# A change to a kernel

A Trainium2 kernel in raw Bass. Each change is traced through the code before it is run; then its result is given, and at the end why.

## The inputs

From the reference program:

~~~python
D_MODEL = 1024
BATCH = 1
SEQ = 256
DEPTH = 2
HEAD_DIM = 64
N_HEADS = D_MODEL // HEAD_DIM
D_FF = 4 * D_MODEL
DECAY_LORA = 64
AAA_LORA = 64
GATE_LORA = 160
N_SHIFT_MIX = 6
BLOCK_Q = 128
N_A_LAYERS = DEPTH // 2
N_B_LAYERS = DEPTH - N_A_LAYERS
NORM_EPS = 1e-6
GN_EPS = 64e-5
N_MIXERS = 2
NEG = -1e30
D_FF_2 = 4 * D_MODEL
RET_HEADS = 4
RET_DK = D_MODEL // RET_HEADS
RET_DV = 2 * RET_DK
RET_CHUNK = 128
RET_THETA = 10000.0
RET_IN = 2 * RET_HEADS * RET_DK + 2 * RET_HEADS * RET_DV
MOBA_HEADS = 8
MOBA_DH = D_MODEL // MOBA_HEADS
MOBA_BLOCK = 256
MOBA_TOPK = 3
MOBA_QCHUNK = 8
ROPE_THETA = 500000.0
ROPE_DIM = MOBA_DH // 4
MOBA_IN = 3 * MOBA_HEADS * MOBA_DH
_drawn_inputs = setup_inputs
def setup_inputs(seed=0):
    out = dict(first_inputs(seed))
    for name, value in second_inputs(seed + 1).items():
        if name != "x":
            out[name + "_2"] = value
    return out
def setup_inputs(seed=0):
    import zlib
    import numpy as np
    out = dict(_drawn_inputs(seed))
    spreads = {}
    factors = {'rwkv_w1': 8.0,
     'rwkv_w2': 8.0,
     'rwkv_a0': 2.977,
     'rwkv_a1': 3.052,
     'rwkv_a2': 3.171,
     'rwkv_k_k': 4.025,
     'rwkv_lnx_w': 2.787,
     'rwkv_lnx_b': 5.155,
     'kv_norm_g': 2.99,
     'k_norm_g': 5.84,
     'attn_norm_g': 5.918,
     'q_norm_g': 6.089,
     'ln_mlp_post_1_2': 2.787,
     'ln_mix_post_1_2': 2.904}
    for name, (base, spread) in spreads.items():
        noise = np.random.default_rng([zlib.crc32(name.encode()), seed]).standard_normal(out[name].shape)
        drawn = base * np.exp(spread * noise) if base else spread * noise
        out[name] = __import__('jax').numpy.asarray(drawn.astype(out[name].dtype))
    for name, factor in factors.items():
        out[name] = (out[name] * factor).astype(out[name].dtype)
    return out
~~~

## The kernel

This version passes the check below. Parts that the changes do not touch are left out, as marked.

~~~python
from contextlib import ExitStack
import numpy as np
import concourse.bass as bass
from concourse import mybir
F32 = mybir.dt.float32
F32R = mybir.dt.float32r
ACT = mybir.ActivationFunctionType
ALU = mybir.AluOpType
AXX = mybir.AxisListType.X
P = 128
D = 1024
T = 256
FF = 4096
MT = T // P
KT = D // P
# ... lines 16 to 18 left out
HD = 64
# ... lines 20 to 51 left out
U0, CHUNK0, READ_COUNT, UNITS = plan()
# ... lines 53 to 56 left out
TURNS = [("rwkv", "rwkv_norm_g", 8, True, 0), ("rwo", None, 8, False, 0), ("mlp0", "mlp_norm_g0", 8, True, 0),
# ... lines 58 to 62 left out
def turn_counts():
    turned, split, normed, b, s, n = [], [], [], 0, 0, 0
    for name, _, kt, norm, _ in TURNS:
# ... lines 66 to 117 left out
    for rows, sign in ((ROPE_1, 1.0), (ROPE_2, -1.0)):
# ... lines 119 to 121 left out
def build(nc, a, out):
    with ExitStack() as ctx:
        def sb(name, shape, dt=F32):
            return ctx.enter_context(nc.sbuf_tensor(name, shape, dt))
        def sem(name):
            return ctx.enter_context(nc.semaphore(name))
# ... lines 128 to 143 left out
        psum = [ctx.enter_context(nc.psum_tensor(f"bank{i}", [P, 512], F32)) for i in range(8)]
        def at(off, *dims):
# ... lines 146 to 151 left out
            return v.rearrange(f"p ({' '.join(names)}) -> p {' '.join(names)}", **dict(zip(names, dims)))
# ... lines 153 to 183 left out
        rT, kT, V, G = at(14592, KT, T), at(16640, KT, T), at(18688, MT, D), at(20736, MT, D)
# ... lines 185 to 191 left out
        AR = at(4128, KT * 2, 2, P)
        BE = aT
        Y = at(0, MT, D)
        MB, TI_, TT_ = (at(10496 + 1024 * i, 2, 2, 4, HD) for i in (0, 2, 3))
        CORNER, JOIN = (at(11520 + 512 * i, KT, HD) for i in range(2))
        PM = [at(1024, 2, 2, 4, HD), at(8240, 2, 2, 4, HD)]
        MBM = [[at(23296, 2, 2, 4, HD), at(0, 2, 2, 4, HD)], [at(1024, 2, 2, 4, HD), at(9264, 2, 2, 4, HD)]]
        HALF_BANK, INVERSE_BANK, STEP_BANK, JOIN_BANK = ((4, 5), (6, 7)), (0, 1), (4, 6), (5, 7)
        TOP, LOW = slice(0, HD), slice(HD, P)
        FIRST_KEYS = [MBM[0][0], PM[1]]
# ... lines 202 to 208 left out
        SR = [at(16128 + 256 * l, 256) for l in range(2)]
# ... lines 210 to 235 left out
        raw_landed = [sem(f"raw_landed{i}") for i in range(RAW_RING)]
        hi_done, lo_done, unit_used = sem("hi_done"), sem("lo_done"), sem("unit_used")
        acc_read = {"act": sem("acc_read_act"), "dve": sem("acc_read_dve")}
        spread_in, odd_read = sem("spread_in"), sem("odd_read")
        x_in = [sem(f"x_in{i}") for i in range(4)]
        ident_in, const_in, vecs_in, lora_in = sem("ident_in"), sem("const_in"), sem("vecs_in"), sem("lora_in")
        lnrow_in, fox_in, ret_in, moba_in = sem("lnrow_in"), sem("fox_in"), sem("ret_in"), sem("moba_in")
        post_in, out_done = sem("post_in"), sem("out_done")
        ss_done, ms_done, sd_done, rstd_done, xn_ready = (sem(n) for n in (
            "ss_done", "ms_done", "sd_done", "rstd_done", "xn_ready"))
        xn_act = sem("xn_act")
        turned, turned_hi, turned_lo, hT_ready = sem("turned"), sem("turned_hi"), sem("turned_lo"), sem("hT_ready")
        residual, eps_ready = sem("residual"), sem("eps_ready")
        row_ready, half_done = sem("row_ready"), sem("half_done")
        first_columns = sem("first_columns")
        differences, rate_weighted = sem("differences"), sem("rate_weighted")
        pss_done, pms_done, psd_done, ptmp_done = (sem(n) for n in (
            "pss_done", "pms_done", "psd_done", "ptmp_done"))
        up_done, up_low, up_sum, square_done, h_hi, h_lo = (sem(n) for n in (
            "up_done", "up_low", "up_sum", "square_done", "h_hi", "h_lo"))
        dve_step, pool_step = sem("dve_step"), sem("pool_step")
        first_mixed, first_hi, first_lo, mixed, mix_hi, mix_lo, lora1, lora1_act, lora2, lora2_read = (sem(n) for n in (
            "first_mixed", "first_hi", "first_lo", "mixed", "mix_hi", "mix_lo", "lora1", "lora1_act", "lora2", "lora2_read"))
        lw_ready, centred, exps_ready, sq_ready, sums_ready, sums_ms, sums_sd, rn_ready, rn_spread, spread_read = (
            sem(n) for n in ("lw_ready", "centred", "exps_ready", "sq_ready", "sums_ready", "sums_ms", "sums_sd",
                             "rn_ready", "rn_spread", "spread_read"))
        bonus_prod, bonus_sum, bonus_read, prepared, rho_ready, scale_ready = (sem(n) for n in (
            "bonus_prod", "bonus_sum", "bonus_read", "prepared", "rho_ready", "scale_ready"))
        pair_prod, pair_masked, half_prod, half_ready, inv_prod, inv_doubled, step_prod, doubled, last_doubled = (sem(n) for n in (
            "pair_prod", "pair_masked", "half_prod", "half_ready", "inv_prod", "inv_doubled", "step_prod", "doubled",
            "last_doubled"))
        first_masked, level_masked, bonus_copied, bonus_turned = (sem(n) for n in (
            "first_masked", "level_masked", "bonus_copied", "bonus_turned"))
        beta_prod, beta_ready, turn_prod, ti_ready, tt_ready, corner_prod, corner_ready, p1_prod, p1_ready, \
            t12_prod, t12_ready, t22_ready = (sem(n) for n in (
                "beta_prod", "beta_ready", "turn_prod", "ti_ready", "tt_ready", "corner_prod",
                "corner_ready", "p1_prod", "p1_ready", "t12_prod", "t12_ready", "t22_ready"))
        rhs_prod, rhs_ready, sa_prod, sa_ready, y_prod, y_ready, keys_turned, keys_ready, state_prod, \
            state_ready = (sem(n) for n in (
# ... lines 275 to 281 stand in the diff
            "wf_hi", "wf_lo", "f_prod", "f_z", "f_abs", "f_ln", "negc_ready", "zeroed", "bias_in"))
        logits, masked, maxed, expd, e_turned, pt_ready, av_prod, att_out = (sem(n) for n in (
            "logits", "masked", "maxed", "expd", "e_turned", "pt_ready", "av_prod", "att_out"))
        rope_zeroed, roped = sem("rope_zeroed"), sem("roped")
        def rope_apart(v, h):
            return v.rearrange("p k (f g h e) -> p (k f) h g e", f=4, g=4, h=2)[:, :, h]
        def rope_halves(v, h):
            return v.rearrange("p k (f h g e) -> p (k f) h g e", f=4, g=4, h=2)[:, :, h]
        def rope_unit(u):
            return U0["mq"] <= u < U0["mv"]
        rotated, scores, decayed, ret_prod, ret_ss, ret_ms, ret_sd, ret_out = (sem(n) for n in (
# ... lines 293 to 297 left out
        def _(sp):
# ... lines 299 to 325 left out
            for name, kt, nn in GEMMS:
                if kt:
                    for i in range(nn * kt // UK):
# ... lines 329 to 331 left out
                        if name == "rwo" and i == 3:
                            sp.wait_ge(gate_ready, 4)
# ... lines 334 to 345 left out
        def _(act):
            done = [0]
            def hi_unit(u):
                act.wait_ge(raw_landed[u % RAW_RING], raw_full(u))
                for e in range(2):
                    ks = slice(e * UK // 2, (e + 1) * UK // 2)
                    if u >= SPLIT_RING:
                        act.wait_ge(unit_used, 2 * (u - SPLIT_RING) + e + 1)
                    high, full = whi[:, u % SPLIT_RING, ks], raw[:, u % RAW_RING, ks]
                    if rope_unit(u):
                        act.activation(rope_halves(high, 0), rope_apart(full, 0), ACT.Copy)
                        high, full = rope_halves(high, 1), rope_apart(full, 1)
                    act.activation(high, full, ACT.Copy).then_inc(hi_done, 1)
# ... lines 359 to 375 left out
            def norm_first():
# ... lines 377 to 383 left out
                for f in range(2):
                    s = slice(f * UN, (f + 1) * UN)
                    act.activation(XN[:, 1, s], X[:, 1, s], ACT.Copy, scale=norm_rstd[:, 1:2]).then_inc(xn_act, 1)
            def fetch(func, i=0):
                act.activation(small[:, i:i + 1], eps_col, func)
            def turn_hi(name, banks=None):
                i = TI[name]
                _, g, kt, _, half = TURNS[i]
                for b in banks or range(kt // 2):
# ... lines 393 to 396 left out
                    if g is None:
                        x = turn_slot(name, b)
                        act.activation(XH[:, x:x + 2], src, ACT.Copy).then_inc(turned_hi, 1)
                        continue
                    for j in range(2):
                        k = 2 * b + j
                        ins = act.activation(XH[:, half * KT + k], src[:, j], ACT.Copy, scale=gain(g, k))
                    ins.then_inc(turned_hi, 1)
            def read_chunk(name, n, put, ahead=False):
                g, kt = CHUNK0[name] + n, dict((q[0], q[1]) for q in GEMMS)[name]
                ue = U0[name] + (n + 1) * kt // UK
                hi_upto(ue + 1)
                act.wait_ge(unit_used, 2 * (ue))
                if ahead:
                    hi_upto(ue + 2)
                for j in range(2):
                    put(n, j, psum[(g % 2) * 2 + j]).then_inc(acc_read["act"], 1)
            def by_feature(dst):
                return lambda n, j, b: act.activation(
                    dst[:, 4 * n + 2 * j:4 * n + 2 * j + 2], b[:, :].rearrange("p (a t) -> p a t", a=2), ACT.Copy)
            def squared_and_scaled(dst, g):
                def put(n, j, b):
# ... lines 419 to 422 left out
                    for e in range(2):
                        ins = act.activation(dst[:, k + e], b[:, e * T:(e + 1) * T], ACT.Copy, scale=gain(g, k + e))
                    return ins
                return put
            def by_token_plain(dst):
                return lambda n, j, b: act.activation(dst[:, j, n * UN:(n + 1) * UN], b[:, :], ACT.Copy)
            def by_token(dst, func=ACT.Copy):
                return lambda n, j, b: act.activation(dst[:, j, n * UN:(n + 1) * UN], b[:, :], func,
                                                      scale=norm_rstd[:, j:j + 1])
            def mlp(i, after):
                b, name, t0 = U0[f"mlp{i}"], f"mlp{i}", 4 * MLP_STEPS * i
                def low_half(t):
                    if t % 4 < 3:
                        act.wait_ge(up_done, (t0 + t) // 4 * 3 + t % 4 + 1)
                    else:
                        act.wait_ge(unit_used, 2 * (b + (t - 3 if t > 3 else 2)))
                    if t0 + t >= 4:
                        act.wait_ge(up_sum, t0 + t - 3)
                    act.activation(UPL[:, t % 4], psum[up_bank(t)][:, T:2 * T], ACT.Copy).then_inc(up_low, 1)
                def hidden_hi(t):
                    act.wait_ge(square_done, t0 + t + 1)
                    act.activation(XH[:, KT + t % 8], HID[:, t % 4], ACT.Copy).then_inc(h_hi, 1)
# ... lines 445 to 466 left out
            def post_norm(i, u_of, bank0):
                order = squares_order(i)
                hi_upto(u_of(0) + 1)
                for q, (n, m) in enumerate(order):
# ... lines 471 to 475 left out
                    else:
                        act.wait_ge(unit_used, 2 * (u_of(n)))
# ... lines 478 to 504 left out
            def attention(a0, heads, L, E, PT, ring, name):
                for h in range(1, heads + 1):
                    if 2 <= h < heads:
                        head_exp(a0, h, L, E)
                    if h >= 1:
# ... lines 510 to 513 left out
                        act.activation(PT[:, g % ring], psum[probabilities_bank(g)][:, 0:384], ACT.Copy)\
# ... lines 515 to 519 left out
            def first_turned(b):
                act.wait_ge(turned, b + 1)
                for j in range(2):
                    k = 2 * b + j
                    ins = act.activation(hT[:, k], bank_kt(4 + b)[:, j], ACT.Copy, scale=gain("rwkv_norm_g", k))
                ins.then_inc(hT_ready, 1)
            def first_to_hi(b):
                act.wait_ge(first_mixed, b + 1)
                act.activation(XH[:, 2 * b:2 * b + 2], XM[0][:, 2 * b:2 * b + 2], ACT.Copy).then_inc(first_hi, 1)
# ... lines 529 to 536 left out
            def mix_to_hi(order, half):
                act.wait_ge(mixed, order)
                act.activation(XH[:, half * KT:(half + 1) * KT], XM[order % 2], ACT.Copy).then_inc(mix_hi, 1)
            hi_upto(3)
            act.wait_ge(differences, 4)
            for k in range(KT):
                ins = act.activation(XA[:, k], xxT[:, k], ACT.Copy, scale=gain("mu4", k))
            ins.then_inc(rate_weighted, 1)
            read_chunk("k", 0, by_feature(kT))
            hi_upto(4)
            mix_to_hi(2, 1)
            read_chunk("k", 1, by_feature(kT))
            hi_upto(6)
            act.wait_ge(lora1, 2)
            for q, (dst, func) in enumerate(((tw, ACT.Tanh), (ta, ACT.Copy))):
# ... lines 552 to 555 left out
            read_chunk("v", 0, by_token_plain(V))
# ... lines 557 to 571 left out
            act.activation(lwT, sT, ACT.Copy, scale=-float(np.exp(-0.5))).then_inc(lw_ready, 1)
# ... lines 573 to 585 left out
            read_chunk("v", 1, by_token_plain(V))
# ... lines 587 to 594 left out
            for b in range(4):
                act.wait_ge(lora2, 8 + b + 1)
                act.activation(G[:, b // 2, (b % 2) * UN:(b % 2 + 1) * UN], psum[4 + b][:, :], ACT.Copy)\
                    .then_inc(lora2_read, 1)
            act.wait_ge(prepared, 4)
            read_chunk("r", 0, by_feature(rT))
            hi_upto(U0["r"] + 4)
            def keys(c):
                for f in range(2):
                    act.wait_ge(first_masked, 2 * c + f + 1)
                    act.activation(MB[:, :, f], psum[4 * (1 - c) + f][:, :].rearrange("p (q h s) -> p q h s", q=2, h=4),
# ... lines 606 to 612 stand in the diff
            def norm_square(r):
                act.wait_ge(y_centred, r + 1)
                act.activation(YQS[r], Y[:, r // 2, (r % 2) * UN:(r % 2 + 1) * UN], ACT.Square).then_inc(y_squared, 1)
            def norm_root(r):
                act.wait_ge(eps_ready, 2)
                act.wait_ge(gn_ms, r + 1)
                act.activation(gn_var, gn_var, ACT.Sqrt, scale=1.0 / HD, bias=gn_eps).then_inc(gn_sd, 1)
            def group_norm(r):
# ... lines 621 to 629 stand in the diff
                        even, odd = (psum[b][:, 0:T].rearrange("p (h s) -> p h s", h=4) for b in HALF_BANK[q])
                        act.wait_ge(half_prod, 10 * c + 2 * i + q + 1)
# ... lines 632 to 651 stand in the diff
                for f in range(2):
                    act.wait_ge(t12_prod, 2 * c + f + 1)
                    act.activation(PM[c][TOP, :, f], psum[6 + f][TOP, :].rearrange("p (q h s) -> p q h s", q=2, h=4),
                                   ACT.Copy, scale=-1.0).then_inc(t12_ready, 1)
                if c:
                    norm_square(1)
                for g in range(4):
                    G_ = 4 * c + g
                    if c and g == 3:
                        norm_root(2)
                    act.wait_ge(rhs_prod, G_ + 1)
                    act.activation(SR[g % 2], psum[4][:, 0:256], ACT.Copy, scale=-1.0).then_inc(rhs_ready, 1)
                    if c and g == 0:
                        norm_root(1)
                    if c == 0 and g == 0:
                        act.wait_ge(bonus_turned, 1)
                        for q in range(2):
                            act.activation(
                                bonus[:, q * NH:(q + 1) * NH].rearrange("p (b j f) -> p j b f", b=2, j=4),
                                psum[5][:, T + q * P:T + (q + 1) * P].rearrange("p (j w) -> p j w", j=4)[:, :, 0:4]
                                .rearrange("p j (b f) -> p j b f", b=2), ACT.Copy).then_inc(bonus_read, 1)
                    if c == 0:
                        act.wait_ge(keys_turned, g + 1)
                        act.activation(KB, psum[6][:, :].rearrange("p (h s) -> p h s", h=4), ACT.Copy)\
# ... lines 676 to 679 left out
                    act.activation(SA[g % 2], psum[4][:, 256:512], ACT.Copy).then_inc(sa_ready, 1)
# ... lines 681 to 683 left out
                    act.activation(Y[:, c, g * 256:(g + 1) * 256], psum[5][:, 0:256], ACT.Copy).then_inc(y_ready, 1)
# ... lines 685 to 698 left out
            read_chunk("fk", 0, squared_and_scaled(fK, "k_norm_g"), True)
# ... lines 700 to 704 left out
            read_chunk("fk", 1, squared_and_scaled(fK, "k_norm_g"), True)
            act.wait_ge(fox_in, 16 * 3)
            act.activation(WFH, wf.rearrange("p k n -> p (k n)"), ACT.Copy).then_inc(wf_hi, 1)
# ... lines 708 to 710 left out
            read_chunk("fq", 0, squared_and_scaled(fQ, "q_norm_g"), True)
            read_chunk("fq", 1, squared_and_scaled(fQ, "q_norm_g"), True)
# ... lines 713 to 719 left out
            read_chunk("fv", 0, by_token(fV), True)
# ... lines 721 to 724 left out
            read_chunk("fv", 1, by_token(fV))
# ... lines 726 to 743 left out
            for n in range(4):
                read_chunk("rv", n, by_token(rV), True)
# ... lines 746 to 756 left out
            read_chunk("rg", 0, gates_of, True)
# ... lines 758 to 760 left out
            read_chunk("rg", 1, gates_of, True)
# ... lines 762 to 765 left out
            read_chunk("rg", 2, gates_of, True)
# ... lines 767 to 776 left out
            read_chunk("rg", 3, gates_of)
# ... lines 778 to 798 left out
            read_chunk("mv", 0, by_token(mV))
# ... lines 800 to 803 left out
            read_chunk("mv", 1, by_token(mV))
# ... lines 805 to 817 left out
        def _(dve):
# ... lines 819 to 838 left out
            def stats(name):
# ... lines 840 to 850 left out
                elif name in ("mlp2", "mlp3"):
# ... lines 852 to 867 left out
            def turn_lo(name, banks=None):
                i = TI[name]
                _, g, kt, _, half = TURNS[i]
# ... lines 871 to 882 left out
            def residual_chunks(name, after):
                for n in range(2):
# ... lines 885 to 889 left out
                    dve.wait_ge(unit_used, 2 * (ue))
# ... lines 891 to 893 left out
            def mlp(i, after):
# ... lines 895 to 922 left out
                if after:
                    for n in range(2):
# ... lines 925 to 927 left out
                        dve.wait_ge(unit_used, 2 * (b + MLP_UNITS - 1 + n))
# ... lines 929 to 934 left out
            def post_norm(i, ue, bank0, row):
# ... lines 936 to 938 left out
                def gained(n, m):
                    if n == 0 and i in (1, 2):
                        dve.wait_ge(unit_used, 2 * (ue - 1))
# ... lines 942 to 1072 left out
            dve.wait_ge(acc_read["act"], READ_COUNT[CHUNK0["k"] + 1][1])
# ... lines 1074 to 1105 left out
            r16 = rT.rearrange("p k (c t) -> p (k c) t", c=2)
# ... lines 1107 to 1114 left out
            dve.tensor_tensor(k16, k16, E2[:, :, 1:LW], ALU.mult).then_inc(kappa_ready, 1)
# ... lines 1116 to 1125 left out
            def prepare(c):
# ... lines 1127 to 1130 left out
                for f in range(2):
                    dve.wait_ge(turn_prod, 2 * c + f + 1)
                    step(dve.tensor_tensor(TI_[:, :, f], bank8(bank + 2 + f), eight(0), ALU.mult))
                    dve.tensor_tensor(TI_[:, :, f], TI_[:, :, f], eight(1), ALU.add).then_inc(ti_ready, 1)
# ... lines 1135 to 1138 left out
                for q in range(2):
                    dve.transpose(flat(TT_[:, q]), flat(TI_[:, q])).then_inc(tt_ready, 1)
            def level(c, i, work):
                rows = slice(0, P if i < 4 else HD)
                for q in range(2):
                    n = 10 * c + 2 * i + q
                    dve.wait_ge(inv_prod, n + 1)
                    ti = flat(TI_[rows, q])
                    dve.tensor_tensor(ti, ti, psum[INVERSE_BANK[q]][rows, :], ALU.subtract).then_inc(inv_doubled, 1)
                    if i == 4:
                        dve.wait_ge(step_prod, 2 * c + q + 1)
                        tt = flat(TT_[:, q])
                        dve.tensor_tensor(tt, tt, psum[STEP_BANK[q]][:, :], ALU.subtract).then_inc(last_doubled, 1)
                if i < 4:
                    for q in range(2):
                        dve.wait_ge(inv_doubled, 10 * c + 2 * i + q + 1)
                        dve.transpose(flat(TT_[:, q]), flat(TI_[:, q])).then_inc(doubled, 1)
                work(i)
            def pair_mask(c, g):
# ... lines 1158 to 1160 left out
                if c == 0 and g < 2:
                    dve.wait_ge(cleared, g + 1)
# ... lines 1163 to 1168 left out
            def state(g):
                dve.wait_ge(state_prod, g + 1)
                for pp in range(2):
                    p = 2 * g + pp
                    dve.scalar_tensor_tensor(S0[:, p].rearrange("p (f d) -> p f d", f=2),
# ... lines 1174 to 1176 left out
                                             ALU.mult, ALU.mult).then_inc(state_ready, 1)
            def group_norm(r, part):
                y2 = Y[:, r // 2, (r % 2) * UN:(r % 2 + 1) * UN]
                y = y2.rearrange("p (h d) -> p h d", h=8)
                if part == 0:
                    dve.wait_ge(y_ready, 2 * r + 2)
                    step(dve.tensor_reduce(gn_sum, y, AXX, ALU.add))
                elif part == 1:
                    dve.scalar_tensor_tensor(y, gn_sum.unsqueeze(2).broadcast_to((P, 8, HD)), -1.0 / HD, y, ALU.mult,
                                             ALU.add).then_inc(y_centred, 1)
                elif part == 2:
                    dve.wait_ge(y_squared, r + 1)
                    dve.tensor_reduce(gn_var, YQS[r].rearrange("p (h d) -> p h d", h=8), AXX, ALU.add).then_inc(gn_ms, 1)
                elif part == 3:
                    dve.wait_ge(gn_sd, r + 1)
                    step(dve.reciprocal(gn_var, gn_var))
                    step(dve.tensor_tensor(y, y, gn_var.unsqueeze(2).broadcast_to((P, 8, HD)), ALU.mult))
                elif part == 4:
                    dve.wait_ge(gate_ready, r + 1)
                    step(dve.tensor_tensor(y2, y2, G[:, r // 2, (r % 2) * UN:(r % 2 + 1) * UN], ALU.mult))
                else:
                    v = W[:, (r % 2) * UN:(r % 2 + 1) * UN] if r >= 2 else V[:, 0, r * UN:(r + 1) * UN]
# ... lines 1199 to 1205 stand in the diff
                for q in {2: (0,), 4: (1,)}.get(i, ()):
                    dve.wait_ge(rho_ready, q + 1)
                    dve.wait_ge(kappa_ready, 1)
                    dve.wait_ge(lo_done, 2 * (U0["rwo"]))
                    for p in range(4 * q, 4 * q + 4):
                        ins = dve.scalar_tensor_tensor(BONUS[:, p].rearrange("p (c t) -> p c t", c=2),
                                                       AR[:, 2 * p:2 * p + 2, 1], gain("r_k", p),
                                                       k16[:, 2 * p:2 * p + 2], ALU.mult, ALU.mult)
                    ins.then_inc(bonus_prod, 1)
            def norm_work(i):
                for r, part in (((0, 2),), ((0, 3),), ((0, 4),), ((0, 5),), ((1, 0), (1, 1)))[i]:
# ... lines 1217 to 1269 left out
            dve.wait_ge(acc_read["act"], READ_COUNT[CHUNK0["fk"] + 1][1])
# ... lines 1271 to 1294 left out
            dve.wait_ge(acc_read["act"], READ_COUNT[CHUNK0["fq"] + 1][1])
# ... lines 1296 to 1311 left out
            for i, (name, dst) in enumerate((("rq", rQ), ("rk", rK))):
                for n in range(2):
# ... lines 1314 to 1316 left out
                    dve.wait_ge(unit_used, 2 * (ue))
                    for j in range(2):
# ... lines 1319 to 1322 left out
                        ins.then_inc(acc_read["dve"], 1)
                        dve.wait_ge(acc_read["dve"], READ_COUNT[g][1] - 1 + j)
# ... lines 1325 to 1340 left out
            def head_norm(h):
# ... lines 1342 to 1344 left out
                dve.wait_ge(acc_read["act"], READ_COUNT[CHUNK0["rg"] + h][1])
# ... lines 1346 to 1390 left out
            def read_turned(name, dst, n):
                g, ue = CHUNK0[name] + n, U0[name] + 2 * (n + 1)
                lo_upto(ue + 1)
                dve.wait_ge(unit_used, 2 * (ue))
                for j in range(2):
# ... lines 1396 to 1398 left out
                    dve.tensor_tensor(tmp[ROPE_1], src[ROPE_2], sin2[ROPE_2], ALU.mult).then_inc(acc_read["dve"], 1)
                    dve.wait_ge(acc_read["dve"], READ_COUNT[g][1] - 1 + j)
# ... lines 1401 to 1417 left out
        def _(pool):
# ... lines 1419 to 1421 left out
            def level_masks(c):
# ... lines 1423 to 1427 left out
                for i in range(1, 5):
                    for q in range(2):
                        if i >= 2:
                            pool.wait_ge(half_prod, 10 * c + 2 * (i - 2) + q + 1)
                        pool.tensor_tensor(MBM[c][i % 2][:, q].rearrange("p f h s -> p (f h) s"),
                                           MB[:, q].rearrange("p f h s -> p (f h) s"),
                                           masks[:, 2 + i:3 + i].broadcast_to((P, KT, HD)), ALU.mult)\
                            .then_inc(level_masked, 1)
            def gate(r):
                c, cols, n = r // 2, slice((r % 2) * UN, (r % 2 + 1) * UN), 3 * r
                v, gt = V[:, c, cols], G[:, c, cols]
                w = W[:, cols] if c else v
                bs = bonus[:, c * NH + (r % 2) * 8:c * NH + (r % 2) * 8 + 8]
# ... lines 1441 to 1448 stand in the diff
                pool.tensor_tensor(w, w, LNROW[:, 1, cols], ALU.add).then_inc(pool_step, 1)
                pool.wait_ge(pool_step, n + 2)
# ... lines 1451 to 1456 stand in the diff
            pool.wait_ge(rho_ready, 2)
            pool.memset(M2[0][HD:P, :, :, 0:HD].rearrange("p h b t -> p (h b) t"), 0.0).then_inc(cleared, 1)
# ... lines 1459 to 1471 stand in the diff
            pool.dma_start(fbias[0:NH, :], a["f_bias"]).then_inc(fox_in, 16)
            pool.dma_start(fCAUSAL, a["causal"]).then_inc(fox_in, 16)
            pool.dma_start(SPREAD.rearrange("p k f -> p (k f)"), a["head_spread"]).then_inc(spread_in, 16)
            pool.memset(fKP, 0.0).then_inc(zeroed, 1)
            pool.wait_ge(zeroed, 1)
            pool.wait_ge(negc_ready, 1)
            for f in range(2):
                pool.dma_start(fKP[HD * (1 - f):HD * (1 - f) + 1, f:NH:2, :], negc[8 * f:8 * f + 8, :])\
                    .then_inc(bias_in, 16)
            for f in (1, 0):
# ... lines 1482 to 1500 left out
        def _(pe):
# ... lines 1502 to 1549 left out
            def pair_by_parts(parts, b, tiles):
                high, low = parts
                high(b)
                for o, wh, wl, x, first, _ in tiles:
# ... lines 1554 to 1556 left out
                for o, wh, _, x, _, last in tiles:
# ... lines 1558 to 1562 left out
            def chunk(name, n, form, half=0, kts=KT, ready=None, by_rows=False, mids=(), parts=None):
                g = CHUNK0[name] + n
                if g >= 2 and READ_COUNT[g - 2][0] != "sum":
                    who, c = READ_COUNT[g - 2]
                    pe.wait_ge(acc_read[who], c)
                for kg in range(kts // UK):
# ... lines 1569 to 1573 left out
                    for k in range(UK):
# ... lines 1575 to 1582 left out
                        if parts:
                            if k % 2 == 0:
                                pe.wait_ge(lo_done, 2 * u + k // 2 + 1)
                                pair_by_parts(parts, kt // 2, [
# ... lines 1587 to 1589 left out
                                    for e in range(2) for f in range(UK)]).then_inc(unit_used, 1)
# ... lines 1591 to 1606 left out
                        if k % 2:
                            ins.then_inc(unit_used, 1)
                    if by_rows and kg == kts // UK - 1:
                        pe.wait_ge(lo_done, 2 * u + 2)
                        for m in range(MT):
# ... lines 1612 to 1616 left out
                            ins.then_inc(unit_used if m else half_done, 2 if m else 1)
# ... lines 1618 to 1623 left out
            def mlp(i, after):
                b, name, t0 = U0[f"mlp{i}"], f"mlp{i}", 4 * MLP_STEPS * i
                def up(u, j, kg):
                    for k2 in range(0, UK, 2):
                        kt = kg * UK + k2
                        pe.wait_ge(lo_done, 2 * u + k2 // 2 + 1)
                        if j == 0 and kt == 0 and i >= 2:
# ... lines 1631 to 1638 left out
                            for bank, wh, _, e in w:
# ... lines 1640 to 1644 left out
                            ins.then_inc(unit_used, 1)
# ... lines 1646 to 1648 left out
                        for f in range(UK):
# ... lines 1650 to 1662 left out
                            if f == UK - 1:
                                ins.then_inc(unit_used, 1)
                            elif kt + 2 == KT:
                                ins.then_inc(up_done, 1)
                def down(u, n, j):
# ... lines 1668 to 1671 left out
                    for q in range(UK * MT):
# ... lines 1673 to 1682 left out
                        if not by_rows and m and k % 2:
                            ins.then_inc(unit_used, 1)
                    if by_rows:
                        ins.then_inc(unit_used, 2)
# ... lines 1687 to 1725 left out
            def attention(a0, heads, dh, q_of, k_of, E, PT, V_, name, O):
# ... lines 1727 to 1739 left out
                for h in range(heads + 3):
# ... lines 1741 to 1743 left out
                    if 0 <= g < heads:
                        if g == 2:
                            pe.wait_ge(acc_read["act"], READ_COUNT[CHUNK0["mv" if a0 else "fv"] + 1][1])
# ... lines 1747 to 1759 left out
                    elif g >= 0 and g % 2:
# ... lines 1761 to 1808 left out
            pe.wait_ge(acc_read["act"], READ_COUNT[CHUNK0["v"]][1])
# ... lines 1810 to 1833 left out
            def prepare(c):
# ... lines 1835 to 1839 left out
                for turned_ in range(2):
                    for p in range(KT):
                        for f, blk in ((0, 0), (1, 1), (0, 1), (1, 0)):
                            rows, ts, cols = half_tiles(c, f, blk)
                            o = psum[4 * (1 - c) + 2 * turned_ + f][cols, p * HD:(p + 1) * HD]
                            be, kap = BE[rows, p, ts], AR[rows, 2 * p + c, 0, cols]
                            ins = pe.matmul(o, kap if turned_ else be, be if turned_ else kap, start=(p == 0),
                                            stop=(p == KT - 1))
                            if p == KT - 1 and (f, blk) in ((0, 1), (1, 0)):
                                ins.then_inc(turn_prod if turned_ else beta_prod, 1)
# ... lines 1850 to 1863 stand in the diff
                g = CHUNK0["r"] + 1
                pe.wait_ge(acc_read["act"], READ_COUNT[g - 2][1])
                for kt in range(KT):
                    u, k = U0["r"] + 2 + kt // UK, kt % UK
                    pe.wait_ge(lo_done, 2 * u + k // 2 + 1)
                    for f in range(UK):
                        o = psum[2 + f // 2][:, (f % 2) * T:(f % 2 + 1) * T]
                        ins = passes(o, (whi, wlo), (XH, XL),
                                     (slice(None), u % SPLIT_RING, k, slice(f * P, (f + 1) * P)), (slice(None), kt),
                                     kt == 0 and f % 2 == 0, kt == KT - 1 and f % 2 == 1)
                    if k % 2:
                        ins.then_inc(unit_used, 1)
                    yield kt
# ... lines 1877 to 1883 stand in the diff
                for h in range(4):
                    for blk in range(blocks):
                        rows = BLOCKS[blk]
                        ins = pe.matmul(psum[bank][rows, f * T + h * HD:f * T + (h + 1) * HD], w[rows, q, f, h],
                                        x[rows, q, f, h], start=(h == 0 and f == 0), stop=(h == 3 and f == 1))
                return ins
            def halves(c, i, q):
                keys = MBM[c][i % 2] if i else FIRST_KEYS[c]
# ... lines 1892 to 1899 stand in the diff
                else:
                    pe.wait_ge(inv_doubled, 10 * c + 2 * (i - 1) + q + 1)
                    pe.wait_ge(level_masked, 8 * c + 2 * (i - 1) + q + 1)
                for h in range(4):
                    for f in range(2):
                        for blk in range(2):
                            rows, o = BLOCKS[blk], BLOCKS[blk ^ f]
                            ins = pe.matmul(psum[HALF_BANK[q][f]][o, h * HD:(h + 1) * HD], keys[rows, q, f, h],
# ... lines 1908 to 1913 stand in the diff
                        if i:
                            pe.wait_ge(doubled, 8 * c + 2 * (i - 1) + q + 1)
                        else:
                            pe.wait_ge(tt_ready, 2 * c + q + 1)
                    ins = both(INVERSE_BANK[q], TT_, PM[c], q, f, 2 if i < 4 else 1)
                ins.then_inc(inv_prod, 1)
                if i == 4:
                    for f in range(2):
# ... lines 1922 to 1927 stand in the diff
                    p, cols = 4 * q + h, slice(h * HD, (h + 1) * HD)
                    pe.matmul(psum[JOIN_BANK[q]][LOW, cols], CORNER[TOP, p], TI_[TOP, q, 0, h], start=(h == 0), stop=(h == 3))
                    ins = pe.matmul(psum[JOIN_BANK[q]][TOP, cols], CORNER[LOW, p], TT_[LOW, q, 1, h], start=(h == 0),
                                    stop=(h == 3))
# ... lines 1932 to 1940 stand in the diff
            def pair_products(c, g):
                G_ = 4 * c + g
                if g:
                    pe.wait_ge(pair_masked, 4 * G_)
                for pp in range(2):
                    p = 2 * g + pp
                    for s, src in enumerate((kT, BE)):
                        for f in range(2):
                            rows = slice(f * HD, (f + 1) * HD)
                            b = psum[2 * pp + f]
                            w = src[rows, p, c * P:(c + 1) * P]
                            if s == 0:
                                pe.matmul(b[:, 0:2 * P], w, AR[rows, 2 * p + c], start=True, stop=False)
                            else:
                                pe.matmul(b[:, 2 * P:3 * P], w, AR[rows, 2 * p + c, 1], start=False, stop=True)\
                                    .then_inc(pair_prod, 1)
            TOKEN_HALVES = (slice(0, HD), slice(HD, P))
            def carried(c, g, bank, which):
                for pp in range(2):
                    p = 2 * g + pp
                    for t in TOKEN_HALVES:
# ... lines 1962 to 1976 stand in the diff
                pe.wait_ge(inv_doubled, 10 * c + 10)
                if c == 0:
                    pe.wait_ge(kappa_ready, 1)
                    pe.wait_ge(rho_ready, 1)
                    pe.wait_ge(acc_read["act"], READ_COUNT[CHUNK0["r"] + 1][1])
                pair_products(c, 0)
                first_join(c, 1)
                if c == 0:
                    pe.wait_ge(bonus_prod, 2)
                    pe.wait_ge(p1_ready, 1)
                    for p in range(KT):
                        q, j = p // 4, p % 4
                        ins = pe.matmul(psum[5][32 * j:32 * j + 32, 0:T], keep["head_window"][:, 14 - 2 * q:46 - 2 * q],
# ... lines 1990 to 2001 stand in the diff
                        hd = (4 * g + h) * HD
                        pe.wait_ge(pair_masked, 4 * G_ + h + 1)
                        for t in TOKEN_HALVES:
                            ins = pe.matmul(psum[4][t, h * HD:(h + 1) * HD], M2[g % 2][:, h, 0, t], V[:, c, hd:hd + HD],
                                            start=(c == 0 and h == 0), stop=(h == 3))
                    ins.then_inc(rhs_prod, 1)
                    if c == 0 and g == 0:
                        pe.wait_ge(bonus_copied, 1)
                        for q in range(2):
                            ins = pe.transpose(psum[5][:, T + q * P:T + (q + 1) * P], rn[:, q * P:(q + 1) * P], ident[:, :])
# ... lines 2012 to 2014 left out
                    elif c == 0:
                        prepare(1)
                    if c == 0:
                        if g:
                            pe.wait_ge(keys_ready, g)
                        else:
                            pe.wait_ge(t12_ready, 2)
                        for s, src in enumerate((BE, kT)):
                            for pp in range(2):
                                k = (2 * s + pp) * P
                                ins = pe.transpose(psum[6][:, k:k + P], src[:, 2 * g + pp, 0:P], ident[:, :])
                        ins.then_inc(keys_turned, 1)
# ... lines 2027 to 2038 stand in the diff
                    else:
                        pe.wait_ge(bonus_read, 2)
                    if c:
                        carried(c, g, 5, 1)
                    for h in range(4):
                        hd = (4 * g + h) * HD
                        for t in TOKEN_HALVES:
                            pe.matmul(psum[5][t, h * HD:(h + 1) * HD], M2[g % 2][:, h, 1, t], V[:, c, hd:hd + HD],
                                      start=(c == 0 and h == 0), stop=False)
                    pe.wait_ge(sa_ready, G_ + 1)
                    for h in range(4):
                        for t in TOKEN_HALVES:
# ... lines 2051 to 2053 left out
                    if c == 0:
                        pe.wait_ge(keys_ready, g + 1)
                        if g:
                            pe.wait_ge(state_ready, 2 * g)
# ... lines 2058 to 2066 left out
            def both_columns(name, ready, ahead, after=None):
                for kg in range(2):
                    for n in range(2):
                        g, u = CHUNK0[name] + n, U0[name] + 2 * kg + n
                        if kg == 0:
                            pe.wait_ge(acc_read["act"], READ_COUNT[g - 2][1])
                        by_rows = after is None and kg == 1 and n == 1
                        if kg == 0 and n == 0:
                            for b in range(2):
# ... lines 2076 to 2087 left out
                                ins.then_inc(unit_used, 1)
                            continue
                        for q in range(UK * MT):
# ... lines 2091 to 2105 left out
                            if not by_rows and m and k % 2:
                                ins.then_inc(unit_used, 1)
                        if by_rows:
                            ins.then_inc(unit_used, 2)
# ... lines 2110 to 2138 left out
            def first_logits():
                pe.wait_ge(acc_read["act"], READ_COUNT[CHUNK0["fv"]][1])
# ... lines 2141 to 2218 left out
            def first_block_logits():
                pe.wait_ge(acc_read["act"], READ_COUNT[CHUNK0["mv"]][1])
# ... lines 2221 to 2251 left out
    rows = {"lnx_w": f["rwkv_lnx_w"][0], "lnx_b": f["rwkv_lnx_b"][0]}
# ... lines 2253 to 2283 left out
~~~

## The check

Each version is built for the chip and then run in the instruction-level simulator with its race detector on. The run must end, and the outputs must be finite and agree with the reference within bounds. A version can fail by a data race, a semaphore race, a deadlock, NaN or inf, wrong values, a read of memory that it has not written, or a refusal by the build. The simulator fills memory that was never written with NaN and refuses most reads of bytes that still belong to an earlier tile.

## Change 1, to the kernel above

~~~diff
--- before.py
+++ after.py
@@ -275,7 +275,7 @@
                 "rhs_prod", "rhs_ready", "sa_prod", "sa_ready", "y_prod", "y_ready",
                 "keys_turned", "keys_ready", "state_prod", "state_ready"))
         rest_ready, rate_ready = sem("rest_ready"), sem("rate_ready")
-        kappa_ready, cleared = sem("kappa_ready"), sem("cleared")
+        kappa_ready, cleared, tail_zeroed = sem("kappa_ready"), sem("cleared"), sem("tail_zeroed")
         y_centred, y_squared, gn_ms, gn_sd, y_done, gate_ready = (sem(n) for n in (
             "y_centred", "y_squared", "gn_ms", "gn_sd", "y_done", "gate_ready"))
         wf_hi, wf_lo, f_prod, f_z, f_abs, f_ln, negc_ready, zeroed, bias_in = (sem(n) for n in (
@@ -606,7 +606,7 @@
                                    ACT.Copy).then_inc(beta_ready, 1)
             def corner(c):
                 act.wait_ge(corner_prod, c + 1)
-                act.activation(CORNER, psum[4 * c][:, :].rearrange("p (h s) -> p h s", h=KT), ACT.Copy)\
+                act.activation(CORNER, psum[2 * c][:, :].rearrange("p (h s) -> p h s", h=KT), ACT.Copy)\
                     .then_inc(corner_ready, 1)
             keys(0)
             corner(0)
@@ -621,9 +621,7 @@
                 norm_square(r)
                 norm_root(r)
             for c in range(2):
-                if c:
-                    corner(1)
-                else:
+                if c == 0:
                     act.wait_ge(kappa_ready, 1)
                 for i in range(5):
                     for q in range(2):
@@ -632,20 +630,26 @@
                         act.activation(PM[c][:, q, 0], even, ACT.Copy).then_inc(half_ready, 1)
                         for to, source in ((TOP, LOW), (LOW, TOP)):
                             act.activation(PM[c][to, q, 1], odd[source], ACT.Copy).then_inc(half_ready, 1)
-                    if c == 0 and i == 3:
-                        read_chunk("r", 1, by_feature(rT))
+                        if c == 0 and i == 3 and q == 0:
+                            act.wait_ge(unit_used, 2 * (U0["r"] + 4))
+                            for j in range(2):
+                                by_feature(rT)(1, j, psum[2 + j]).then_inc(acc_read["act"], 1)
+                    if c and i == 0:
+                        corner(1)
                     if c == 0 and i == 4:
                         hi_upto(U0["rwo"] + 2)
                     if c and i == 1:
                         norm_root(0)
-                for q in range(2):
+                def join(q):
                     act.wait_ge(p1_prod, 2 * c + q + 1)
                     act.activation(JOIN[:, 4 * q:4 * q + 4],
                                    psum[JOIN_BANK[q]][:, 0:T].rearrange("p (h s) -> p h s", h=4), ACT.Copy)\
                         .then_inc(p1_ready, 1)
+                join(0)
                 for q in range(2):
                     act.wait_ge(last_doubled, 2 * c + q + 1)
                     act.activation(PM[c][LOW, q], TT_[LOW, q], ACT.Copy).then_inc(t22_ready, 1)
+                join(1)
                 if c == 0:
                     act.wait_ge(bonus_sum, 1)
                     act.activation(rn, psum[5][:, 0:T], ACT.Copy).then_inc(bonus_copied, 1)
@@ -1199,7 +1203,7 @@
                     dve.tensor_tensor(y2, y2, v, ALU.add)\
                         .then_inc(y_done, 1)
             def first_work(i):
-                for q in {0: (0,), 4: (1,)}.get(i, ()):
+                for q in {0: (0,), 3: (1,)}.get(i, ()):
                     dve.wait_ge(acc_read["act"], READ_COUNT[CHUNK0["r"] + q][1])
                     s = slice(q * KT, (q + 1) * KT)
                     dve.tensor_tensor(AR[:, s, 1], r16[:, s], E1[:, s, 1:LW], ALU.mult).then_inc(rho_ready, 1)
@@ -1441,8 +1445,8 @@
                 if c == 0:
                     pool.wait_ge(y_prod, 2 * r + 2)
                     pool.wait_ge(state_prod, 2 * r + 2)
-                else:
-                    pool.wait_ge(half_prod, 18)
+                if r:
+                    pool.wait_ge(half_prod, 20)
                 pool.tensor_tensor(w.rearrange("p (h d) -> p h d", h=8), v.rearrange("p (h d) -> p h d", h=8),
                                    bs.unsqueeze(2).broadcast_to((P, 8, HD)), ALU.mult).then_inc(pool_step, 1)
                 pool.wait_ge(pool_step, n + 1)
@@ -1451,6 +1455,10 @@
                 pool.tensor_tensor(w, w, gt, ALU.mult).then_inc(pool_step, 1)
                 pool.wait_ge(pool_step, n + 3)
                 pool.tensor_tensor(gt, gt, LNROW[:, 0, cols], ALU.mult).then_inc(gate_ready, 1)
+            def zero_tail(c):
+                pool.wait_ge(p1_prod, 2 * c + 2)
+                pool.wait_ge(t22_ready, 2 * c + 2)
+                pool.memset(TT_[LOW].rearrange("p q f h s -> p (q f h s)"), 0.0).then_inc(tail_zeroed, 1)
             pool.wait_ge(kappa_ready, 1)
             level_masks(0)
             pool.wait_ge(level_masked, 8)
@@ -1459,13 +1467,18 @@
             pool.wait_ge(lo_done, 2 * (U0["rwo"]))
             for i in range(2):
                 pool.dma_start(LNROW[:, i], a[ROWS[i]].partition_broadcast(P)).then_inc(lnrow_in, 16)
+            zero_tail(0)
             pool.wait_ge(bonus_sum, 1)
             pool.memset(M2[1][HD:P, :, :, 0:HD].rearrange("p h b t -> p (h b) t"), 0.0).then_inc(cleared, 1)
             pool.wait_ge(lnrow_in, 32)
             gate(0)
             level_masks(1)
-            for r in range(1, 4):
-                gate(r)
+            gate(1)
+            pool.wait_ge(gate_ready, 2)
+            zero_tail(1)
+            pool.wait_ge(tail_zeroed, 2)
+            gate(2)
+            gate(3)
             pool.wait_ge(gate_ready, 4)
             pool.wait_ge(h_lo, 4 * MLP_STEPS)
             pool.dma_start(wf.rearrange("p k n -> p (k n)"), a["wf"]).then_inc(fox_in, 16)
@@ -1850,14 +1863,11 @@
             def corner(c):
                 if c == 0:
                     pe.wait_ge(acc_read["act"], READ_COUNT[CHUNK0["r"]][1])
-                else:
-                    pe.wait_ge(sa_ready, 4)
-                    pe.wait_ge(y_ready, 4)
                 for p in range(KT):
                     for f in range(2):
                         rows, ts, _ = half_tiles(c, f, 0)
                         be, kap = BE[rows, p, ts], AR[rows, 2 * p + c, 0, HD:P]
-                        ins = pe.matmul(psum[4 * c][rows, p * HD:(p + 1) * HD], kap if f else be, be if f else kap,
+                        ins = pe.matmul(psum[2 * c][rows, p * HD:(p + 1) * HD], kap if f else be, be if f else kap,
                                         start=(p == 0), stop=(p == KT - 1))
                 ins.then_inc(corner_prod, 1)
             def r_tiles():
@@ -1877,7 +1887,7 @@
             prepare(0)
             corner(0)
             r_second = r_tiles()
-            for _ in range(3):
+            for _ in range(4):
                 next(r_second)
             BLOCKS = (TOP, LOW)
             def both(bank, w, x, q, f, blocks=2):
@@ -1892,8 +1902,10 @@
                 if i == 0:
                     pe.wait_ge(ti_ready, 2 * c + 2)
                     pe.wait_ge(first_masked, 2 * c + 2)
-                    pe.wait_ge(corner_ready, c + 1)
                     pe.wait_ge(beta_ready, 2 * c + 2)
+                    if c and q == 0:
+                        pe.wait_ge(sa_ready, 4)
+                        pe.wait_ge(y_ready, 4)
                     if c and q:
                         pe.wait_ge(keys_ready, 4)
                         pe.wait_ge(state_ready, 8)
@@ -1908,6 +1920,8 @@
                                             TI_[rows, q, f, h], start=(h == 0), stop=(h == 3))
                 ins.then_inc(half_prod, 1)
             def inverse(c, i, q):
+                if c == 0 and i == 0 and q == 0:
+                    pe.wait_ge(corner_ready, 1)
                 for f in range(2):
                     pe.wait_ge(half_ready, 30 * c + 6 * i + 3 * q + 2 * f + 1)
                     if f == 0:
@@ -1922,6 +1936,7 @@
                         ins = both(STEP_BANK[q], PM[c], TT_, q, f)
                     ins.then_inc(step_prod, 1)
             def first_join(c, q):
+                pe.wait_ge(corner_ready, c + 1)
                 pe.wait_ge(inv_doubled, 10 * c + 8 + q + 1)
                 pe.wait_ge(last_doubled, 2 * c + q + 1)
                 for h in range(4):
@@ -1932,9 +1947,10 @@
                 ins.then_inc(p1_prod, 1)
             def second_join(c):
                 pe.wait_ge(p1_ready, 2 * c + 2)
+                pe.wait_ge(t22_ready, 2 * c + 2)
                 for p in range(KT):
                     q, h, cols = p // 4, p % 4, slice(p * HD, (p + 1) * HD)
-                    for f, w, x in ((0, JOIN[LOW, p], TT_[LOW, q, 0, h]), (1, TI_[TOP, q, 1, h], JOIN[TOP, p])):
+                    for f, w, x in ((0, JOIN[LOW, p], PM[c][LOW, q, 0, h]), (1, TI_[TOP, q, 1, h], JOIN[TOP, p])):
                         ins = pe.matmul(psum[6 + f][TOP, cols], w, x, start=(p == 0), stop=(p == KT - 1))
                         if p == KT - 1:
                             ins.then_inc(t12_prod, 1)
@@ -1962,15 +1978,13 @@
                         pe.matmul(psum[bank][t, pp * P:(pp + 1) * P], AR[:, 2 * p + c, which, t], S0[:, p],
                                   start=(pp == 0), stop=False)
             for c in range(2):
-                if c:
-                    corner(1)
                 for i in range(5):
                     halves(c, i, 0)
                     if c == 0 and i < 4:
                         next(r_second)
+                    elif c and i == 0:
+                        corner(1)
                     halves(c, i, 1)
-                    if c == 0 and i == 0:
-                        next(r_second)
                     for q in range(2):
                         inverse(c, i, q)
                 first_join(c, 0)
@@ -1990,12 +2004,15 @@
                                         BONUS[:, p], start=(q == 0), stop=(q == 1))
                     ins.then_inc(bonus_sum, 1)
                     pe.wait_ge(rho_ready, 2)
+                else:
+                    pe.wait_ge(state_ready, 2)
+                    carried(1, 0, 4, 0)
                 second_join(c)
                 for g in range(4):
                     G_ = 4 * c + g
                     if G_:
                         pe.wait_ge(sa_ready, G_)
-                    if c:
+                    if c and g:
                         pe.wait_ge(state_ready, 2 * g + 2)
                         carried(c, g, 4, 0)
                     for h in range(4):
@@ -2027,12 +2044,12 @@
                     pe.wait_ge(rhs_ready, G_ + 1)
                     if g == 0:
                         pe.wait_ge(t12_ready, 2 * c + 2)
-                        pe.wait_ge(t22_ready, 2 * c + 2)
+                        pe.wait_ge(tail_zeroed, c + 1)
                     for h in range(4):
                         p, f = 2 * g + h // 2, h % 2
-                        for t, rows, w in ((TOP, TOP, TT_), (LOW, slice(0, P), PM[c])):
-                            ins = pe.matmul(psum[4][t, 256 + h * HD:256 + (h + 1) * HD], w[rows, p // 4, f, p % 4],
-                                            SR[g % 2][rows, h * HD:(h + 1) * HD], start=(h == 0), stop=(h == 3))
+                        for t, w in zip(TOKEN_HALVES, (TT_, PM[c])):
+                            ins = pe.matmul(psum[4][t, 256 + h * HD:256 + (h + 1) * HD], w[:, p // 4, f, p % 4],
+                                            SR[g % 2][:, h * HD:(h + 1) * HD], start=(h == 0), stop=(h == 3))
                     ins.then_inc(sa_prod, 1)
                     if G_:
                         pe.wait_ge(y_ready, G_)
~~~

### Trace

1. Hunks in order.
 - New semaphore `tail_zeroed`.
 - ACT `corner` reads `psum[2*c]`: chunk 1 moves from bank 4 to bank 2, and the call moves after level i=0.
 - ACT reads the second r chunk inside i=3, q=0, without `hi_upto(ue + 1)`. The p1 copies split into `join(0)`, the t22 copies, `join(1)`.
 - DVE writes rho for q=1 at level 3 instead of 4.
 - Pool: gates with r>0 wait `half_prod` 20. `zero_tail(c)` clears `TT_[LOW]`. The gates and masks keep their order, with `zero_tail(1)` placed between `gate(1)` and `gate(2)`.
 - PE: `corner(1)` goes to bank 2 between `halves(1,0,0)` and `halves(1,0,1)`. Four r tiles come first. The `corner_ready` waits move to `inverse` and `first_join`. `second_join` reads `PM[c][LOW]`. `carried(1,0,4,0)` is hoisted. The sa matmuls use all 128 rows of `TT_`, `PM[c]` and `SR`, and the `t22_ready` wait there becomes `tail_zeroed`.

2. Corner bank. For c=0, `psum[0]` is unchanged. Its next writer is `inverse(0,0,0)` through `INVERSE_BANK[0]` = 0, which now waits `corner_ready` 1. `halves(0,0,q)` writes only banks 4 to 7, so its dropped wait guarded nothing there.
 For c=1 the bank is 2. Earlier users are the pair products of c=0, g=3, whose readers are waited for with `pair_masked` up to 16, and then `prepare(1)`, whose turned products fill banks 2 and 3. DVE reads those for `ti_ready`. `halves(1,0,0)` waits `ti_ready` 4 ahead of `corner(1)` on the same queue, so bank 2 is free.
 The next writer of bank 2 is `pair_products(1,0)` (pp=1, f=0). `first_join(1,0)` before it waits `corner_ready` 2. The bank's lifetime closes at both ends.

3. `CORNER` in SBUF (11520 to 12032). ACT overwrites it in c=1 only after `join(1)` of chunk 0 waited `p1_prod` 2, by which both first joins had read it. `MB` ends at 11520 and `JOIN` starts at 12032, so neither is touched.

4. Waits removed with `corner(1)`: `sa_ready` 4 and `y_ready` 4 protected banks 4 and 5. The first new writer of those is `halves(1,0,0)`, and it has `if c and q == 0` with both waits. Banks 6 and 7 keep `keys_ready` 4 and `state_ready` 8 at q=1.

5. Can the corner order deadlock? PE issues halves q0, corner, halves q1, then inverse. ACT copies half_prod 11 and 12, then waits `corner_prod` 2. From ACT, inverse needs only `half_ready`, and nothing PE must issue before `corner(1)` needs ACT's corner read. No cycle.

6. r tiles. Before: kt 0,1,2 first, then 3 and 4 in i=0, then 5,6,7. Now 0..3 first, then 4,5,6,7 at i=0..3. That is eight yields either way.
 Kt=3 needs `lo_done` 2u+2 (k//2=1), the same value as kt=2. Kt=4 needs the next unit's first half, and moves from behind `halves(0,0,1)` to before it. The old position was already ahead of the first `inv_prod`, so DVE must supply that half before level 0, and `hi_upto(U0["r"] + 4)` on ACT precedes. PE can proceed.

7. ACT read at i=3, q=0. It waits `half_prod` 7, copies, then waits `unit_used` 2*(U0["r"]+4). Kt=7 is the tile issued after `halves(0,3,0)` and before `halves(0,3,1)`, so it does not depend on ACT's q=1 copies. Banks are `psum[2 + j]`, the ones `r_tiles` fills; destinations are rT 4..5 and 6..7; there are two `acc_read` increments as before.
 Does the dropped `hi_upto` starve anyone? Unit r+4 is now split at i=4. ACT reaches it through `half_prod` 9 and 10, which need `inv_doubled` 7 and 8, posted by level 3 before its work. The printed `first_work` contains no low-half call, and `lo_done` 2*U0["rwo"] covers only earlier units. Other low-half calls are in left-out lines and are not guessed at.

8. rho at level 3. DVE in work(3) waits the ACT read of step 7, which needs `inv_doubled` 5, Pool's `level_masked` 5 and PE tiles. All come before work(3). It writes `AR[:, 8:16, 1]`; corner and prepare read index 0 only. Bonus q=1 stays at level 4 with `rho_ready` 2. No cycle and no overlap in the printed readers.

9. `zero_tail`. Readers of `TT_[LOW]` before it: the inverse products of levels 0 to 3, `first_join` (`TT_[LOW, q, 1, h]`), the step products, DVE's last subtraction, and ACT's t22 copies. Pool waits `p1_prod` 2c+2; the Trainium skill's TensorE page says matmuls complete in program order, so earlier PE reads are done too. It also waits `t22_ready` 2c+2, which lies behind `last_doubled`. `second_join` no longer reads `TT_`.
 Next reader: sa at g=0 waits `tail_zeroed` c+1. Next writer after chunk 0: DVE's chunk-1 transposes. They already had to follow the g=3 sa read of `TT_[TOP]`; the wait is in left-out lines 1135 to 1138. That sa follows `tail_zeroed` 1, so the order carries over. The memset is fp32 in SBUF, partitions 64 to 127, 1024 contiguous elements, legal on Pool.

10. Values. Top tokens: `TT_` over 128 rows is T11 rows plus zeros times finite SR, the same sum as before. Low tokens: `PM[c]` over 128 rows as before, with TOP from t12 and LOW from t22. SR is written on all rows by `act.activation(SR[g % 2], ...)`. `second_join` uses `PM[c][LOW, q, 0, h]`, an unscaled copy of the `TT_` slice, guarded by `t22_ready` 2c+2. That wait also stands for the one removed from sa.

11. ACT join order. `join(0)` waits p1_prod 1 and reads bank 5; t22 writes `PM[c][LOW, q]` after `last_doubled`, hence after the step products that read it; `join(1)` reads bank 7. PE's bonus products wait `p1_ready` 1 for bank 5. `second_join` waits `p1_ready` 2c+2 and its banks 6 and 7 are drained. Closure `join` is called inside the same trip, so c is right.

12. Hoisted `carried(1, 0, 4, 0)`. Bank 4 was the step bank, read by DVE; `first_join(1,0)` waited `last_doubled` 3. Start falls on pp=0 for each token half, and pp=1 then overwrites cleared bits. The rhs products use start only for c=0, so they add in columns 0..255. `if c and g` avoids a second carry, and `second_join` touches banks 6 and 7 only. Accumulation is intact.

13. Pool queue. Order: masks(0), zero_tail(0), cleared 2, gate(0), masks(1), gate(1), zero_tail(1), gate(2), gate(3). Zero_tail(0) needs `p1_prod` 2 and `t22_ready` 2, neither of which needs cleared 2. Gate(1) waits `half_prod` 20, which needs level masks of chunk 1, already issued. DVE in `norm_work` needs only `gate_ready` 1 (parts (0,4), (0,5)), delivered by gate(0) ahead of that wait. Zero_tail(1) needs `p1_prod` 4 and `t22_ready` 4, independent of later gates. `pool_step` counts n=3r keep their order. Threshold 20 is stricter than the former 18.

14. Weighing. No fault is found in the printed lines. The riskiest new access is the Pool memset of `TT_[LOW]` against the PE and ACT readers, closed by `pool.wait_ge(p1_prod, 2 * c + 2)`, `pool.wait_ge(t22_ready, 2 * c + 2)` and PE's `tail_zeroed` wait. The residual risk is the dropped `hi_upto` meeting an unseen DVE low-half call. The forecast is a pass.

Verdict before the run: it passes the check (chance of passing: 87 in 100).

### Result

The version passed the check. It also gave the right result on a Trainium2 chip.

## Why change 1 passed

A near version failed with a data race:

~~~text
RaceCondition: Serialization hazard (Pool instruction with Q7 core 4 writing SBUF partitions 64-79 then Pool instruction with Q7 core 0 writing SBUF partitions 64-79): the earlier instruction is Pool instruction #35 and engine Pool is only synchronized with Pool instructions through #34 when the current instruction issues; two Q7 cores both reading, or both writing, the same 16 SBUF partitions at the same time can corrupt data and hang the Pool engine (seen on trn2 hardware). Make the Pool engine wait for the earlier instruction's completion before it issues the current one.
Earlier instruction:
[cut]
~~~

From that version to this one:

~~~diff
--- before.py
+++ after.py
@@ -1475,5 +1475,7 @@
             level_masks(1)
             gate(1)
+            pool.wait_ge(gate_ready, 2)
             zero_tail(1)
+            pool.wait_ge(tail_zeroed, 2)
             gate(2)
             gate(3)
~~~

The place most easily broken is on the Pool queue, around `zero_tail(1)`. Its memset covers `TT_[LOW]`, which starts at partition 64, so Q7 core 0 writes partitions 64-79. The last `tensor_tensor` of `gate(1)` starts at partition 0, so core 4 writes those same partitions. Different buffers do not help: the message's rule concerns two cores both reading, or both writing, the same 16 partitions, and Pool issue order is no barrier between cores.

`pool.wait_ge(gate_ready, 2)` makes that instruction finish first. `pool.wait_ge(tail_zeroed, 2)` does the same before `gate(2)` goes back to start 0.

The near version lacks both lines. Its message has core 4 writing first and core 0 second, with Pool synchronized only through #34. The pair is `gate(1)`'s last instruction (#35) and the memset, since the two added waits beside `zero_tail(1)` are the only lines that differ and only the memset follows a start-0 instruction there: the one before it is covered by `pool.wait_ge(pool_step, n + 3)`, while nothing waits for the last. The memset's own waits, `p1_prod` 4 and `t22_ready` 4, do not imply it.

Elsewhere, `cleared` 2 before `gate(0)` is ordered through the pair masks of g=1 and `y_prod` 2. `zero_tail(0)` follows a memset that also starts at 64.

The trace in hindsight. The outcome was reached without the risk that the near version shows. Step 13 walked the Pool queue for deadlock and `pool_step` counts only, and passed over both new waits. Step 14 named the memset "against the PE and ACT readers" and left out its Pool neighbours, whose cores shift when the start moves from 0 to 64. Steps 9 to 12 hold on recount: `p1_prod` 2c+2, `t22_ready` 2c+2, `tail_zeroed` c+1, `last_doubled` 3. Step 9's ordering of DVE's chunk-1 transposes rested on left-out lines, as did step 7's doubt about the dropped `hi_upto`; the pass settles both for this checker, and the correct chip output agrees.

To carry over. When a Pool compute instruction starting at partition 64 is placed next to ones starting at 0, check for a completion wait on each side, even if their buffers are disjoint, because different Q7 cores then serve the same 16 partitions.
